# A change to a kernel

A Trainium2 kernel in raw Bass. Each change is traced through the code before it is run; then its result is given, and at the end why.

## The inputs

From the reference program:

~~~python
D_MODEL = 1024
BATCH = 1
SEQ = 256
DEPTH = 2
CTX_LEN = 256
GRID_W = 64
HEAD_DIM = 64
N_GROUPS = 4
GROUP_W = D_MODEL // N_GROUPS
MIX_W = N_GROUPS * GROUP_W
HEADS_PER_GROUP = GROUP_W // HEAD_DIM
CHUNK = 128
DIFF_D = HEAD_DIM // 2
NA_ROWS = 8
NA_COLS = 16
NA_QCOLS = 16
NA_KCOLS = 32
N_EXPERTS = 16
EXPERT_FF = D_MODEL
CAPACITY_FACTOR = 2
ROPE_BASE = 10000.0
EPS = 1e-6
DIFF_Q_BLOCK = 128
A_END = 2 * GROUP_W
B_END = A_END + GROUP_W
C_END = B_END + 3 * GROUP_W
IN_W = C_END + 3 * GROUP_W
N_MIXERS = 2
N_LRU_LAYERS = (DEPTH + 1) // 2
N_POOL_LAYERS = DEPTH // 2
D_FF = 11 * D_MODEL // 4
D_RNN = 5 * D_MODEL // 4
LRU_HEADS = 16
LRU_HEAD_DIM = D_RNN // LRU_HEADS
CONV_WIDTH = 4
LRU_C = 8.0
POOL_WINDOWS = (2, 4, 8, 16)
POOL_GROUPS = len(POOL_WINDOWS)
POOL_GROUP_DIM = D_MODEL // POOL_GROUPS
PLE_DIM = 256
RMS_EPS = 1e-6
_drawn_inputs = setup_inputs
def setup_inputs(seed=0):
    out = dict(first_inputs(seed))
    for name, value in second_inputs(seed + 1).items():
        if name != "x":
            out[name + "_2"] = value
    return out
def setup_inputs(seed=0):
    import zlib
    import numpy as np
    out = dict(_drawn_inputs(seed))
    spreads = {}
    factors = {'norm1_g': 5.895,
     'norm2_g': 5.801,
     'head_out_g': 4.436,
     'sgu_b': 199.858,
     'diff_qn_g': 8.0,
     'diff_kn_g': 8.0,
     'diff_lambda': 3.467,
     'na_qn_g': 8.0,
     'na_kn_g': 8.0,
     'na_rpb': 8.0,
     'lru_conv_b_2': 167.872,
     'lru_b_a_2': 200.0,
     'lru_b_x_2': 200.0,
     'pool_b_2': 56.217,
     'ple_norm_2': 194.432,
     'ffn1_norm_2': 8.0,
     'mix_norm_2': 5.462,
     'lru_w_a_2': 41.592,
     'lru_w_x_2': 23.392,
     'lru_a_param_2': 37.936,
     'pool_scale_2': 6.268,
     'ffn2_norm_2': 8.0,
     'lru_w_in_2': 8.0,
     'lru_conv_w_2': 8.0,
     'lru_w_out_2': 8.0,
     'ple_w_gate_2': 2.841}
    for name, (base, spread) in spreads.items():
        noise = np.random.default_rng([zlib.crc32(name.encode()), seed]).standard_normal(out[name].shape)
        drawn = base * np.exp(spread * noise) if base else spread * noise
        out[name] = jnp.asarray(drawn.astype(out[name].dtype))
    for name, factor in factors.items():
        out[name] = (out[name] * factor).astype(out[name].dtype)
    return out
~~~

## The kernel

This version passes the check below. Parts that the changes do not touch are left out, as marked.

~~~python
from contextlib import ExitStack
import math
import numpy as np
import concourse.bass as bass
from concourse import mybir
F32 = mybir.dt.float32
F32R = mybir.dt.float32r
BF16 = mybir.dt.bfloat16
ALU = mybir.AluOpType
ACT = mybir.ActivationFunctionType
AX = mybir.AxisListType.X
P = 128
D = 1024
KT = D // P
N = 256
LAYERS = 2
# ... lines 17 to 23 left out
EXPERTS = 16
# ... lines 25 to 38 left out
SLOTS = 7
SLOT = 4096
# ... lines 41 to 43 left out
        "b_a": 10, "b_x": 10, "a_param": 10, "pool_b": 8, "pool_scale": 8, "final_norm": 8}
VEC2_W = sum(VEC2.values())
ROWS = {"c_gain": 2 * DIFF, "c_gain_swapped": 2 * DIFF, "d_gain": 2 * HEAD, "lambda": 4 * DIFF}
ROWS_W = sum(ROWS.values())
CONST = {"ident": P, "slot_row": CAP, "slot_col": 1, "band_c": P // DIFF, "band_d": P // HEAD, "cos": 4 * DIFF, "sin": 4 * DIFF}
CONST_W = sum(CONST.values())
ATT = {"cs_d": 2 * P, "cos_n": 2 * N, "sin_n": 2 * N, "no_bias": N}
ATT_W = sum(ATT.values())
def columns(parts, name):
    at = 0
    for key, width in parts.items():
        if key == name:
            return slice(at, at + width)
        at += width
# ... lines 58 to 63 stand in the diff
    out = []
    for o in range(RT):
        first = o * P // LRU_HEAD * LRU_HEAD
        last = (o * P + P - 1) // LRU_HEAD * LRU_HEAD + LRU_HEAD - 1
        out += [(o, k) for k in range(first // P, last // P + 1)]
    return out
PAIRS = lru_pairs()
COUNTS = {
    "rows_loaded": 32, "cs_loaded": 16, "att_loaded": 16, "rel_bias_loaded": 16,
    "proj_done": 18, "proj_read_act": 14, "proj_read_dve": 4,
    "mix_squares": 3, "mix_sums": 3, "mix_std": 3, "c_normed": 1, "c_swapped": 2, "v_normed": 1, "qk_ready": 2,
    "qk_turned": 8, "qk_t_act": 4, "qk_t_dve": 4, "sgu_mixed": 1, "sgu_done": 1,
    "fourier_uv": 4, "uv_ready": 4, "fourier_done": 4, "fourier_read": 2,
    "c_bands": 16, "d_bands": 16, "c_scores": 32, "c_max": 32, "c_exp": 32, "c_weights": 16, "c_turned": 16, "c_wt": 16, "c_pv": 16, "c_out": 4,
    "d_scores": 16, "d_max": 16, "d_exp": 16, "d_turned": 16, "d_wt": 16, "d_pv": 16, "d_out": 16,
# ... lines 79 to 85 stand in the diff
}
SETUP = {"memsets": 1, "expand": 2, "lru_abs": 3, "lru_rate": 4}
def before(name, layer):
    return COUNTS[name] * layer
LAST_GROUP = 3 * KT
def proj_jobs(layer):
    tiles = range(4)
    own = range(4) if layer == 0 else range(2)
    if layer == 0:
        jobs = [(c, t, 0, 512, "act") for c in range(2) for t in own]
    else:
        jobs = [(c, t, 0, 512, "act") for c in range(2) for t in own]
        jobs += [(c, t, 256, 256, "act") for c in range(2) for t in (2, 3)]
# ... lines 99 to 102 left out
def build(nc, dram, out_t):
    ctx = ExitStack()
    with ctx:
# ... lines 106 to 108 left out
        def sem(name):
            if name not in sems:
                sems[name] = ctx.enter_context(nc.semaphore(name))
            return sems[name]
        def large(stack, suffix, dt):
            return [stack.enter_context(nc.sbuf_tensor(name + suffix, shape, dt)) for name, shape in (
                ("ring", [P, 4, SLOT]), ("ring_top", [P, SLOTS - 4, SLOT]), ("h_buf", [P, KT, 2 * N]), ("arena", [P, 16384]))]
# ... lines 116 to 118 left out
        x_res = sb("x_res", [P, KT, 2 * N])
# ... lines 120 to 138 left out
        def part(lo, hi):
            return arena[:, lo:hi]
# ... lines 141 to 183 left out
        spread_rows = h_flat_r[:, 3072:4096].rearrange("p (s w t) -> p s w t", s=2, w=2)
        aff_bc = part(6144, 7168).rearrange("p (g t) -> p g t", g=4)
        expand_in = part(8192, 8704)[0:64, :]
        def h_tok(l):
            at = arena_r[:, 10240:14336] if l == 0 else arena_r[:, 8192:10240]
            return at.rearrange("p (t f) -> p t f", f=D)
        h_tok_rest = [a.rearrange("p (t f) -> p t f", t=4) for a in (arena_r[:, 4096:6144], h_flat_r[:, 0:2048])]
        o_lat, o_ctx = part(6144, 7168), part(7168, 8192)
        def scatter(l):
            at = part(8192, 10240) if l == 0 else part(7168, 8192)
            return at.rearrange("p (s g t) -> p s g t", g=4, t=N)
        def gather(l):
            at = arena_r[:, 14336:16384] if l == 0 else arena_r[:, 5120:6144]
            return at.rearrange("p (t e s) -> p t e s", e=EXPERTS, s=CAP)
# ... lines 198 to 205 stand in the diff
        rstd2 = part(0, 256)
        sq_sum = part(256, 512)
        silu_f = part(512, 1536).rearrange("p (b f t) -> p b f t", b=2, f=2)
        hid_f = part(1536, 2560).rearrange("p (b f t) -> p b f t", b=2, f=2)
        hid = arena_r[:, 4608:4608 + FT * 2 * N].rearrange("p (f t) -> p f t", f=FT)
        down_f = part(15872, 16384).rearrange("p (b t) -> p b t", b=2)
        gate_f, proj_f = (part(a, a + KT * N).rearrange("p (d t) -> p d t", d=KT) for a in (4608, 6656))
        def proj_of(l):
            return proj_f if l else x_res[:, :, N:2 * N]
        l_gate = part(2560, 5120).rearrange("p (o t) -> p o t", o=RT)
        l_pad = part(5120, 5120 + RT * 260).rearrange("p (o t) -> p o t", o=RT)
        l_a = part(5120, 7680).rearrange("p (o t) -> p o t", o=RT)
        l_x = part(7760, 10320).rearrange("p (o t) -> p o t", o=RT)
# ... lines 219 to 255 left out
        scaled_before = [sum(KT * s for j, (_, s) in enumerate(norms[:i]) if not in_halves(j) and not by_token(j))
                         for i in range(len(norms) + 1)]
        NORM_END = scaled_before[-1]
        weights_used = sem("weights_used")
        slot_loaded = [[sem(f"slot_loaded{i}{j}") for j in "ab"] for i in range(SLOTS)]
        chunk_at = {}
        loads, halved = [], []
        def stream(key, *chunks):
            chunk_at[key] = len(loads)
            for dmas, floats in chunks:
                loads.append(dmas)
                halved.append(floats)
        PLAIN, HALVED = (1, 0), (1, SLOT)
        for l in range(LAYERS):
            if l == 0:
                stream(("ada", 0), *[PLAIN] * 4)
            stream(("w_in", l), HALVED, HALVED, HALVED, (2, SLOT), (1, KT * GROUP))
# ... lines 273 to 278 left out
            stream(("experts", l), *[PLAIN] * 6 * (EARLY_PLE + 1))
# ... lines 280 to 296 left out
        def expert_chunk(l, e):
            return chunk_at["experts", l] + 6 * e if e <= EARLY_PLE else chunk_at["expert", l, e]
        parts_of = [2 if n >= chunk_at["ffn", 0] and f else 1 for n, f in enumerate(halved)]
# ... lines 300 to 303 left out
        for l in range(LAYERS):
            for c in range(3, 6):
                parts_of[expert_chunk(l, EXPERTS - 1) + c] = 2
# ... lines 307 to 310 left out
        slot_of, rest_of = [], []
        slot_free, rest_free = [], []
        halved_before = []
        last_user, at = {}, 0
        for n, floats in enumerate(halved):
            halved_before.append(sum(p for f, p in zip(halved[:n], steps_of) if f > 0))
            if n in home_of:
                slot_of.append(None)
                rest_of.append(None)
                slot_free.append(0)
                rest_free.append(0)
                continue
            slots = [at % SLOTS, (at + 1) % SLOTS][:2 if floats else 1]
            at += len(slots)
            slot_of.append(slots[0])
            rest_of.append(slots[-1])
# ... lines 327 to 332 stand in the diff
            return in_ring(ring, ring_top, slot_of[n])
        def halves(n):
            return in_ring(ring_r, ring_top_r, rest_of[n]), in_ring(ring_r, ring_top_r, slot_of[n])
        def loaded(eng, n, j=0):
            if n in home_of:
                same = [a for key, a in HOMES.items() if key[0] == "ada" or home_of[n][0] == "experts"]
                eng.wait_ge(sem("homes_loaded"), 16 * sum(len(a) for a in same))
                return
            same = [m for m in range(n + 1) if slot_of[m] == slot_of[n] and j < parts_of[m]]
            eng.wait_ge(slot_loaded[slot_of[n]][j], 16 * sum(loads[m] for m in same))
        def piece(n, j):
            return slice(halved[n] * j // steps_of[n], halved[n] * (j + 1) // steps_of[n])
        def halve_lead(act, n, j=None):
            for i in range(steps_of[n]) if j is None else (j,):
                loaded(act, n, i * parts_of[n] // steps_of[n])
                act.wait_ge(weights_used, rest_free[n])
                at = piece(n, i)
                act.activation(halves(n)[0][:, at], slot(n)[:, at], ACT.Copy).then_inc(sem("chunk_lead"), 1)
        def halve_rest(dve, n, j=None):
            for i in range(steps_of[n]) if j is None else (j,):
# ... lines 353 to 355 left out
                dve.tensor_tensor(rest, slot(n)[:, at], lead, ALU.subtract).then_inc(sem("chunk_halved"), 1)
# ... lines 357 to 362 left out
        def _(sp):
            loaded = sem("setup_loaded")
            sp.dma_start(cond_in[:, :, :], dram["cond_t"]).then_inc(loaded, 16)
            sp.dma_start(x_res[:, :, :], dram["tokens"]).then_inc(loaded, 16)
            sp.dma_start(vec1[:, :, :], dram["vec1"]).then_inc(loaded, 16)
            sp.dma_start(const[:, :], dram["const"]).then_inc(loaded, 16)
            def later_tables():
                sp.dma_start(vec2[:, :], dram["vec2"]).then_inc(sem("tables_loaded"), 16)
                sp.dma_start(expand_in, dram["expand"]).then_inc(sem("tables_loaded"), 16)
                sp.dma_start(router_sb[:, :, :, :].rearrange("p l k e -> p l (k e)"), dram["router"])\
                    .then_inc(sem("tables_loaded"), 16)
                sp.dma_start(router_sum, dram["router_sum"]).then_inc(sem("tables_loaded"), 16)
            read_to = {}
            loaded_tables = []
            def tables(n):
                l = len(loaded_tables)
                if l == LAYERS or slot_free[n] <= chunk_at["w_in", l] + 4:
                    return
                loaded_tables.append(n)
                sp.wait_ge(sem("proj_done"), len(proj_jobs(l)) + before("proj_done", l))
                first = ATT["cs_d"]
                sp.dma_start(att[:, 0:first], dram["att"][:, 0:first]).then_inc(sem("cs_loaded"), 16)
                sp.dma_start(att[:, first:ATT_W], dram["att"][:, first:ATT_W]).then_inc(sem("att_loaded"), 16)
                sp.dma_start(rel_bias, dram["rel_bias"][l]).then_inc(sem("rel_bias_loaded"), 16)
            def head_tables(l):
                if l > 0:
                    sp.wait_ge(sem("qk_ready"), 2 + before("qk_ready", l - 1))
                    sp.wait_ge(sem("sgu_done"), 1 + before("sgu_done", l - 1))
                    sp.wait_ge(sem("moe_added"), LAST_GROUP + KT + before("moe_added", l - 1))
                sp.dma_start(rows[:, :], dram["rows"][l]).then_inc(sem("rows_loaded"), 16)
# ... lines 393 to 398 stand in the diff
                width //= parts_of[n]
                pieces = range(parts_of[n]) if pieces is None else pieces
                read_to[name] = at + P * width * len(pieces)
                lo += width * pieces[0]
                for j in pieces:
                    src = dram[name][at:at + P * width].rearrange("(p n) -> p n", p=P)
                    sp.dma_start(slot(n)[:, lo:lo + width], src).then_inc(slot_loaded[slot_of[n]][j], 16)
                    at += P * width
                    lo += width
            def load_home(name, l, c, array, at):
                src = dram[array][at:at + P * SLOT].rearrange("(p n) -> p n", p=P)
                width = SLOT // len(HOMES[name, l, c])
                for j, home in enumerate(HOMES[name, l, c]):
                    cols_ = src[:, width * j:width * j + width]
                    if len(home.shape) == 3:
                        cols_ = cols_.rearrange("p (k t) -> p k t", k=KT)
                    sp.dma_start(home, cols_).then_inc(sem("homes_loaded"), 16)
            def load_expert_home(c):
                e, which = divmod(c, 6)
                load_home("experts", 1, c, ("exp_gate", "exp_up", "exp_down")[which // 2],
                          P * SLOT * (2 * (EXPERTS + e) + which % 2))
            def ada(step):
                first = read_to.get("ada_w", 0)
                for j in range(4):
                    if chunk_at["ada", step] + j in home_of:
                        read_to["ada_w"] += P * SLOT
                    else:
                        load(chunk_at["ada", step] + j, "ada_w", SLOT)
                if step == 5:
                    sp.wait_ge(sem("d_pv"), len(units(0)))
                    load_home("ada", 5, 0, "ada_w", first)
            def ffn(i):
                n = chunk_at["ffn", i]
                for c in range(PAIRED):
                    load(n + c, "ffn_w", SLOT)
                for d in range(KT):
                    load(n + PAIRED + d, "ffn_w", FT * P)
            for l in range(LAYERS):
                n = chunk_at["w_in", l]
                if l == 0:
                    a = chunk_at["ada", 0]
                    load(n, "w_in", SLOT, pieces=(0,))
                    for i in range(2):
                        load(a + i, "ada_w", SLOT)
                    load(n, "w_in", SLOT, pieces=(1,))
                    for i in range(2, 4):
                        load(a + i, "ada_w", SLOT)
                    later_tables()
                else:
                    load(n, "w_in", SLOT)
                for i in range(1, 3):
                    load(n + i, "w_in", SLOT)
                head_tables(l)
                load(n + 3, "w_in", KT * GROUP)
                load(n + 3, "w_in", KT * GROUP, lo=KT * GROUP, first=False)
                load(n + 4, "w_in", KT * GROUP)
                if l == 0:
                    for step in range(1, 5):
                        ada(step)
                for i in range(2):
                    load(chunk_at["w_out", l] + i, "w_out", SLOT)
                if l == 0:
                    for step in range(5, 6):
                        ada(step)
                for e in range(EXPERTS):
# ... lines 464 to 473 stand in the diff
                        else:
                            load(expert_chunk(l, e) + c, name, SLOT)
                    if l and e == EARLY_PLE:
                        load(chunk_at["ple_proj", 0], "ple_w", 2 * D + 2 * N)
            for l in range(LAYERS):
                ffn(2 * l)
                if l == 0:
                    n = chunk_at["lru", 0]
                    for first, branch in ((n, D_RNN), (n + 5, 0)):
                        for i in range(0, RT, 4):
                            load(first + i // 4, "lru_w", D * min(4, RT - i))
                        if branch:
                            load(n + 3, "lru_w", P * len(PAIRS))
# ... lines 487 to 495 left out
                load(n, "ple_w", SLOT)
                load(n + 1, "ple_w", SLOT)
            for lo in (0, KT // 2):
                hi = lo + KT // 2
                sp.wait_ge(sem("norm_scaled"), NORM_END - KT + hi)
                sp.dma_start(out_t[:, N * lo:N * hi].rearrange("p (k t) -> p k t", k=KT // 2), h_buf[:, lo:hi, 0:N])\
                    .then_inc(sem("out_stored"), 16)
            sp.wait_ge(sem("out_stored"), 32)
        @block.gpsimd
        def _(pool):
            for l in range(LAYERS):
# ... lines 507 to 511 left out
                for u, (q, h) in enumerate(units(l)):
# ... lines 513 to 524 left out
                for u, (q, h) in enumerate(units(l)):
# ... lines 526 to 553 left out
        def norm_squares(act, i, added):
            width = norms[i][0]
            name, start, tiles = added
            for k in range(KT):
                if k % tiles == 0:
                    act.wait_ge(sem(name), start + k // tiles + 1)
                act.activation(squares(i)[:, k, 0:width], x_res[:, k, 0:width], ACT.Square).then_inc(sem("norm_squares"), 1)
# ... lines 561 to 569 left out
        def square(act, i, d):
            act.activation(squares(i)[:, d, :], x_res[:, d, 0:N], ACT.Square).then_inc(sem("norm_squares"), 1)
        def lead(act, d, gain):
            act.activation(h_lead[:, d, :], x_res[:, d, 0:N], ACT.Copy, scale=gain(d)).then_inc(sem("norm_led"), 1)
        def rest(dve, i, d, gain):
            dve.wait_ge(sem("norm_led"), KT * sum(in_halves(j) for j in range(i)) + d + 1)
            dve.scalar_tensor_tensor(h_rest[:, d, :], x_res[:, d, 0:N], gain(d), h_lead[:, d, :],
# ... lines 577 to 608 left out
        def first_scale(dve, link, rs, s, tiles):
            at = slice(N * s, N * s + N)
            for k in tiles:
                ins = dve.tensor_tensor(in_exact[:, k, at], x_res[:, k, at], rs[:, at], ALU.mult)
# ... lines 613 to 627 left out
        def norm_in_dve(dve, link, i, rs, gain, shift):
# ... lines 629 to 636 left out
            for j, (s, k) in enumerate(todo):
# ... lines 638 to 645 left out
                dve.scalar_tensor_tensor(in_exact[:, k, at], x_res[:, k, at], gain[:, k, s:s + 1], rs[:, at],
# ... lines 647 to 656 left out
        def tokens_of(l, j):
            s, which, a = j // 4, j // 2 % 2, j % 2
            return (which + s) % 2, 2 * s + a, (4, 5, 6, 1, 2, 3, 1, 2)[j]
        def turned_first(l):
            return 6 if l == 0 else 4
        def norm_tiles(dve, i, rs, gain, tiles):
            for k in tiles:
                for s in range(norms[i][1]):
                    lo = s * N
                    dve.scalar_tensor_tensor(h_buf[:, k, lo:lo + N], x_res[:, k, lo:lo + N], gain(k, s),
# ... lines 667 to 680 left out
        def _(pe):
            owed = [0]
            def release(mm):
                if owed[0]:
                    mm.then_inc(weights_used, owed[0])
# ... lines 686 to 707 left out
            def chunk(n):
                loaded(pe, n)
            def ada_products(step, pieces=range(KT // 2)):
# ... lines 711 to 714 left out
                for k in (2 * i + half for i in pieces for half in range(2)):
                    if k % 2 == 0:
                        chunk(n + k // 2)
                    for j in range(4):
                        at = 2048 * (k % 2) + 512 * j
                        c = n + k // 2
                        w = HOMES[home_of[c]][k % 2][:, 512 * j:512 * j + 512] if c in home_of else slot(c)[:, at:at + 512]
# ... lines 722 to 724 left out
                    if k % 2:
                        mm.then_inc(weights_used, 1)
            def first_ada_products(half, c):
# ... lines 728 to 730 left out
                chunk(n)
                for k in range(KT // 2 * c, KT // 2 * c + KT // 2):
                    for j in range(4):
                        at = 1024 * (k % 4) + 256 * j
                        mm = pe.matmul(ps[32 * j:32 * j + 32, 7, 256 * half:256 * half + 256], cond[:, k, :],
                                       slot(n)[:, at:at + 256], start=k == 0, stop=k == KT - 1)
                mm.then_inc(weights_used, 1)
# ... lines 738 to 821 left out
            def fourier_tokens(l, s):
# ... lines 823 to 828 left out
                for nt in range(2):
                    step = 0
                    for a in range(2):
                        for w, table in enumerate((cos_n, sin_n)):
# ... lines 833 to 845 left out
            def turn_qk(l, which, blocks):
                src = (qk_c, qk_d)[which]
                if which == 0:
                    for engine in ("act", "dve"):
                        pe.wait_ge(sem(f"proj_read_{engine}"), sum(j[4] == engine for j in proj_jobs(l)) + before(f"proj_read_{engine}", l))
                pe.wait_ge(sem("qk_ready"), which + 1 + before("qk_ready", l))
                for b in blocks:
                    for t in range(4 if l == 0 or b >= 2 else 2):
                        mm = pe.transpose(ps[:, b, P * t:P * t + P], src[:, t, P * b:P * b + P], ident)
# ... lines 855 to 857 left out
            def attention_c(l):
# ... lines 859 to 879 left out
                for u, (q, h) in enumerate(todo):
# ... lines 881 to 922 left out
            def attention_d(l):
# ... lines 924 to 936 left out
                for u, (q, h) in enumerate(todo):
# ... lines 938 to 1023 left out
            def token_logits(l, batch):
                if batch == 0:
                    pe.wait_ge(sem("router_scaled"), 1 + before("router_scaled", l))
                for s in range(2 if l == 0 else 1):
                    at = slice(N * s, N * s + N)
                    for k in range(4 * batch, 4 * batch + 4):
                        if s == 0:
                            pe.wait_ge(sem("mix_added"), k + 1 + before("mix_added", l))
                        mm = pe.matmul(ps[32 * (k % 4):32 * (k % 4) + EXPERTS, 0, at], router_scaled[:, s, k, :], x_res[:, k, at],
# ... lines 1033 to 1042 left out
            def turn_tokens(l, j):
                half, t, bank = tokens_of(l, j)
                for k in range(4):
                    mm = pe.transpose(ps[:, bank, P * k:P * k + P], x_res[:, 4 * half + k, P * t:P * t + P], ident)
# ... lines 1047 to 1053 left out
                    release(pe.matmul(out, squares(i)[:, 0, own], mean_col[:, :], start=True, stop=False))
                    mm = pe.matmul(out, squares(i)[:, KT - 1, own], mean_col[:, :], start=False, stop=True)
                mm.then_inc(sem("norm_mean"), 1)
            def route(l):
                tiles = 4 if l == 0 else 2
                streams = tiles // 2
                rows_ = 48 if l == 0 else 16
                token_logits(l, 1)
                token_means(l)
                sum_logits(l)
                pe.wait_ge(sem("mix_added"), KT + before("mix_added", l))
                first = 3 if l == 0 else turned_first(l)
                for j in range(first):
                    turn_tokens(l, j)
# ... lines 1068 to 1074 stand in the diff
                    ada_products(5, range(3))
                if l:
                    stay_busy(3, 31)
                pe.wait_ge(sem("slots"), 1 + before("slots", l))
# ... lines 1079 to 1085 stand in the diff
                    stay_busy(3, 2)
                gather_half(l, 0)
            def gather_half(l, half):
                streams = 2 if l == 0 else 1
                banks = 4 * streams
                if half:
                    pe.wait_ge(sem("gather_ready"), streams + 1 + before("gather_ready", l))
                    pe.wait_ge(sem("moe_added"), KT + before("moe_added", l))
                    if l:
                        pe.wait_ge(sem("ple_proj_copied"), 4)
                for b in range(banks):
                    s, pair = divmod(b, 4)
                    if half == 0 and b == 4:
                        for j in (6, 7):
# ... lines 1100 to 1128 left out
            def spread_group(l, s):
                pe.wait_ge(sem("setup_made"), SETUP["expand"])
                pe.wait_ge(sem("spread_rows"), s + 1 + before("spread_rows", l))
                if s:
                    pe.wait_ge(sem("scatter_ready"), s + before("scatter_ready", l))
                for g in range(4):
                    mm = pe.matmul(ps[:, 4 + g, :], expand[:, P * g:P * g + P],
                                   spread_rows[0:64, s, :, :].rearrange("p w t -> p (w t)"), start=True, stop=True)
                mm.then_inc(sem("spread"), 1)
# ... lines 1138 to 1142 left out
                        pe.wait_ge(sem("moe_added"), KT * g + d - 3 + before("moe_added", l))
                    for s in range(streams):
                        mm = pe.matmul(ps[:, moe_bank(l, g, d), N * s:N * s + N], (o_lat, o_ctx)[s][:, P * d:P * d + P],
                                       scatter(l)[:, s, g, :], start=True, stop=True)
                    mm.then_inc(sem("moe_out"), 1)
            def expert_product(out, stationary, c, at, start, stop):
                if c not in home_of:
                    mm = pe.matmul(out, stationary, slot(c)[:, at:at + 512], start=start, stop=stop)
                    release(mm)
                    return mm
                homes = HOMES[home_of[c]]
                j, at = divmod(at, SLOT // len(homes))
                if len(homes[j].shape) == 2:
# ... lines 1156 to 1161 stand in the diff
                hid_t = hid_exp_t[:, 0:8 * m].rearrange("p (j h m) -> p j h m", j=4, h=2)
                for e in range(EXPERTS):
                    g, j = divmod(e, 4)
                    n = expert_chunk(l, e)
                    if e % 8 == 0:
                        pe.wait_ge(sem("picked_act"), 2 * streams * (e // 8 + 1) + before("picked_act", l))
                        pe.wait_ge(sem("picked_dve"), 2 * streams * (e // 8 + 1) + before("picked_dve", l))
                    xe = picked_of(l)[:, e % 8, :, :]
                    for which in range(2):
                        for k in range(KT):
                            c = n + 2 * which + k // 4
                            if k % 4 * parts_of[c] % 4 == 0:
                                loaded(pe, c, k % 4 // 2)
                            if k == 0 and which == 0 and e:
                                pe.wait_ge(sem("exp_silu"), e + before("exp_silu", l))
                            if k == 0 and which == 1 and e:
                                pe.wait_ge(sem("exp_hid"), e + before("exp_hid", l))
                            for half in range(2):
# ... lines 1180 to 1185 stand in the diff
                            spread_group(l, which)
                        elif e == 0 and which:
                            spread_group(l, 0)
                    if j == 0 and g:
                        scatter_group(l, g - 1)
                    if e == 7:
                        gather_half(l, 1)
                    pe.wait_ge(sem("exp_hid"), e + 1 + before("exp_hid", l))
                    for b in range(4):
                        mm = pe.transpose(ps[:, 2, P * b:P * b + P], hid_exp[:, P * b:P * b + P], ident)
                    mm.then_inc(sem("exp_turned"), 1)
                    pe.wait_ge(sem("exp_hid_t"), e + 1 + before("exp_hid_t", l))
                    if e:
                        pe.wait_ge(sem("o_read"), 2 * e + before("o_read", l))
                    for k in range(KT):
                        c = n + 4 + k // 4
                        if k % 4 * parts_of[c] % 4 == 0:
                            loaded(pe, c, k % 4 // 2)
                        for half in range(2):
# ... lines 1205 to 1210 stand in the diff
                        early_ple()
                scatter_group(l, 3)
            def early_ple():
                w = slot(chunk_at["ple_proj", 0])
                p = w[:, 2 * D:2 * D + 2 * N].rearrange("p (k t) -> p k t", k=2)
                loaded(pe, chunk_at["ple_proj", 0])
                pe.wait_ge(sem("moe_added"), KT + before("moe_added", 1))
                for d in range(KT):
                    for k in range(2):
                        at = D * k + P * d
                        mm = pe.matmul(ps[:, 4 + d // 2, N * (d % 2):N * (d % 2) + N], w[:, at:at + P], p[:, k, :],
                                       start=k == 0, stop=k == 1)
                    if d % 2:
# ... lines 1224 to 1284 left out
            def pool_map(g):
                w = slot(chunk_at["pool", 0])
                pe.wait_ge(sem("pool_gained"), 2 * g + 2)
                pe.wait_ge(sem("ffn_added"), 2 * KT + max(2 * g + 2, 4 + g + 1))
                for t in range(2):
                    for k in (2 * g, 2 * g + 1):
                        mm = pe.matmul(ps[:, 4 + g, N * t:N * t + N], x_res[:, k, P * t:P * t + P],
# ... lines 1292 to 1304 left out
            def lru(norm):
# ... lines 1306 to 1330 left out
                chunk(n + 3)
                chunk(n + 4)
                pe.wait_ge(sem("lru_read_dve"), 6)
                def gate_out(o, which):
                    return ps[:, 3 + o % 4, N * which:N * which + N]
                def own_tile(o):
# ... lines 1337 to 1340 left out
                    for which in range(2):
                        mm = pe.matmul(gate_out(o, which), slot(n + 3 + which)[:, at:at + P], l_x[:, o, :],
                                       start=which == 0, stop=False, skip_group_check=True)
                        release(mm)
                    return mm
                def shared_head(o, which):
                    upper, lower = (P * PAIRS.index(pair) for pair in ((o, o + 1), (o + 1, o)))
                    w = slot(n + 3 + which)
                    mm = pe.matmul(gate_out(o, which)[P // 2:P], w[:, upper + P // 2:upper + P], l_x[:, o + 1, :],
                                   start=False, stop=True, skip_group_check=True)
                    under = pe.matmul(gate_out(o + 1, which)[0:P // 2], w[:, lower:lower + P // 2], l_x[:, o, :],
# ... lines 1352 to 1354 left out
                for o in range(RT):
                    if o + 1 < RT:
                        mm = own_tile(o + 1)
                    if (o, o + 1) in PAIRS:
                        for which in range(2):
                            mm, under = shared_head(o, which)
# ... lines 1361 to 1393 left out
            def pooling():
                window = slot(chunk_at["pool", 0])[:, KT * GROUP:]
# ... lines 1396 to 1450 left out
            for l in range(LAYERS):
# ... lines 1452 to 1476 left out
                experts(l)
# ... lines 1478 to 1488 left out
            for j, d in enumerate(PLE_ORDER):
# ... lines 1490 to 1495 left out
        def _(act):
# ... lines 1497 to 1501 left out
            def ada_group(step):
                act.wait_ge(weights_used, chunk_at["ada", step] + 4)
                act.activation(ada_rows(step), ps[:, 7, :], ACT.Copy).then_inc(sem("ada_rows"), 1)
            def first_ada(half):
                act.wait_ge(weights_used, chunk_at["ada", 0] + 2 * half + 2)
                own = slice(256 * half, 256 * half + 256)
                act.activation(ada_rows(0)[:, own], ps[:, 7, own], ACT.Copy).then_inc(sem("ada_rows"), 1)
            def projection(l, chunks, tiles=range(4)):
                for j, (c, t, lo, width, engine) in enumerate(proj_jobs(l)):
# ... lines 1511 to 1524 left out
            def qk_stats(l):
# ... lines 1526 to 1534 left out
                src = qk_c.rearrange("p t f -> p (t f)").rearrange("p (g w e) -> p g w e", w=2, e=8)
                dst = swapped.rearrange("p (g w e) -> p g w e", w=2, e=8)
                for w in range(2):
                    act.activation(dst[:, :, w, :], src[:, :, 1 - w, :], ACT.Copy).then_inc(sem("c_swapped"), 1)
# ... lines 1539 to 1552 left out
            def read_qk_t(l, which, blocks):
                for b in blocks:
                    act.wait_ge(sem("qk_turned"), (b + 1 if which == 0 else 5 + D_TURNS.index(b)) + before("qk_turned", l))
                    width = 512 if l == 0 or b >= 2 else N
                    act.activation(qk_t[:, b, 0:width], ps[:, b, 0:width], ACT.Copy).then_inc(sem("qk_t_act"), 1)
            def attention_c(l):
# ... lines 1559 to 1575 left out
                for u, (q, h) in enumerate(todo):
# ... lines 1577 to 1682 left out
            def experts(l):
                m = 2 * CAP if l == 0 else CAP
                streams = m // CAP
                act.wait_ge(sem("spread_rows"), streams + before("spread_rows", l))
                for e in range(EXPERTS):
                    g, j = divmod(e, 4)
                    first = expert_chunk(l, e)
                    act.wait_ge(weights_used, first + 2)
                    act.activation(hid_exp[0:2 * m, :], ps[0:2 * m, 0, :], ACT.Silu).then_inc(sem("exp_silu"), 1)
                    if l and e == EARLY_PLE + 1:
                        ple_copies(0)
                    if e == 0:
                        for s in range(streams):
                            act.wait_ge(sem("spread"), s + 1 + before("spread", l))
                            act.activation(aff_bc, ps[:, 4:8, 0:N], ACT.Copy).then_inc(sem("aff_copied"), 1)
# ... lines 1698 to 1703 left out
                    act.wait_ge(weights_used, first + 6)
# ... lines 1705 to 1796 left out
            def pool_gains():
                n, gain = chunk_at["pool", 0], norm_gain("mix_norm", 1)
                loaded(act, n)
                for k in range(KT):
                    w = slot(n)[:, GROUP * k:GROUP * k + GROUP]
                    act.activation(w, w, ACT.Copy, scale=gain(k)).then_inc(sem("pool_gained"), 1)
            def pool_biases():
                for d in range(4):
                    act.wait_ge(sem("pool_mapped"), d // 2 + 1)
                    x = x_res[:, d, 0:N]
# ... lines 1807 to 1874 left out
            for l in range(LAYERS):
# ... lines 1876 to 1936 left out
                experts(l)
# ... lines 1938 to 1960 left out
        def _(dve):
# ... lines 1962 to 2000 left out
            def gains(l, which):
                dst, at, name = ((gain1, KT, "norm1_g"), (gain2, 4 * KT, "norm2_g"))[which]
# ... lines 2003 to 2029 left out
            def projection(l):
                for j, (c, t, lo, width, engine) in enumerate(proj_jobs(l)):
# ... lines 2032 to 2035 left out
            def group_sums(l, i, src, lo, n, width):
                dve.wait_ge(sem("mix_squares"), i + 1 + before("mix_squares", l))
                dve.tensor_reduce(mix_ss[:, lo:lo + n], src.rearrange("p (g d) -> p g d", d=width), AX, ALU.add)\
                    .then_inc(sem("mix_sums"), 1)
            def qk_norms(l):
# ... lines 2041 to 2053 left out
                for t in range(4):
                    for src, table in ((qk_c[:, t, :], rope_cos), (sw[:, t, :], rope_sin)):
                        v = src.rearrange("p (w g d) -> p w g d", w=2, d=DIFF)
# ... lines 2057 to 2091 left out
            def read_qk_t(l, which, blocks):
                for b in blocks:
                    dve.wait_ge(sem("qk_turned"), (b + 1 if which == 0 else 5 + D_TURNS.index(b)) + before("qk_turned", l))
                    width = 512 if l == 0 or b >= 2 else N
                    dve.tensor_copy(qk_t[:, b, 0:width], ps[:, b, 0:width]).then_inc(sem("qk_t_dve"), 1)
            def attention_c(l):
# ... lines 2098 to 2125 left out
                for u, (q, h) in enumerate(todo):
# ... lines 2127 to 2206 left out
            def merge(l):
# ... lines 2208 to 2211 left out
                for d in range(KT):
# ... lines 2213 to 2223 left out
                    for s in range(streams):
                        x = x_res[:, d, N * s:N * s + N]
# ... lines 2226 to 2228 left out
            def route(l):
# ... lines 2230 to 2244 left out
                dve.wait_ge(sem("norm_std"), 2 * l + 2)
                dve.reciprocal(tok_rstd[:, 0:tiles], tok_rstd[:, 0:tiles]).then_inc(sem("tok_rstd"), 1)
                dve.wait_ge(sem("tok_rstd"), 1 + before("tok_rstd", l))
                dve.wait_ge(sem("logits"), 5 + before("logits", l))
                link(dve.tensor_tensor(lg, raw, bc(tok_rstd[:, 0:tiles], EXPERTS), ALU.mult))
                link(dve.tensor_tensor(by_stream, by_stream, bc_mid(of_shift, 2), ALU.add))
                link(dve.tensor_reduce(r_max[:, 0:tiles], lg, AX, ALU.max))
                dve.tensor_tensor(lg, lg, bc(r_max[:, 0:tiles], EXPERTS), ALU.subtract).then_inc(sem("logits_shifted"), 1)
                if l == 0:
                    link(dve.memset(aff_t[0:48, :], 0.0))
                dve.wait_ge(sem("logits_exp"), 1 + before("logits_exp", l))
                link(dve.tensor_reduce(r_sum[:, 0:tiles], lg, AX, ALU.add))
                link(dve.reciprocal(r_sum[:, 0:tiles], r_sum[:, 0:tiles]))
# ... lines 2258 to 2264 stand in the diff
                for r in range(CAP // 8):
                    link(dve.max(top8[0:rows_, :], src[0:rows_, :]))
                    link(dve.match_replace(work[0:rows_, :], top8[0:rows_, :], src[0:rows_, :], -1.0))
                    src = work
                link(dve.tensor_scalar(slot_id[0:rows_, :], work[0:rows_, :], -1.0, None, ALU.is_equal))
                ones = bass.AP(one_col[0:rows_, :].tensor, one_col[0:rows_, :].offset, [list(one_col[0:rows_, :].ap[0]), [0, N]])
                link(dve.tensor_tensor_scan(cum[0:rows_, :], ones, slot_id[0:rows_, :], 0.0, ALU.mult, ALU.add))
                dve.tensor_tensor(slot_id[0:rows_, :], cum[0:rows_, :], slot_id[0:rows_, :], ALU.mult).then_inc(sem("slots"), 1)
                def one_hots(lo, hi, s):
                    for t in (2 * s, 2 * s + 1):
                        ins = dve.tensor_tensor(gather(l)[:, t, lo:hi, :], bc(slot_tokens[:, t, lo:hi], CAP), bc_mid(slot_row, hi - lo),
# ... lines 2276 to 2282 stand in the diff
                    ins = dve.tensor_copy(slot_tokens[:, 2 * s:2 * s + 2, :], turned[:, :, 32 * s:32 * s + EXPERTS])
                link(ins)
                one_hots(0, 8, 0).then_inc(sem("gather_ready"), 1)
                token_rest(3)
                if l == 0:
                    token_rest(4)
                    token_rest(5)
                    ada_group(5)
                    one_hots(0, 8, 1).then_inc(sem("gather_ready"), 1)
                    pick(l, 0, (1, 3))
                    token_rest(6)
                    token_rest(7)
                    pick(l, 0, (5, 7))
# ... lines 2296 to 2300 left out
                for s in range(streams):
                    aff, rows_of = aff_t[32 * s:32 * s + EXPERTS, :], spread_rows[:, s, :, :]
# ... lines 2303 to 2305 left out
                    link(dve.tensor_copy(rows_of[0:EXPERTS, 0, :], aff))
                    link(dve.tensor_copy(rows_of[0:EXPERTS, 1, :], slot_id[32 * s:32 * s + EXPERTS, :]))
                    dve.tensor_tensor(rows_of[32:32 + EXPERTS, 0, :], aff, rows_of[0:EXPERTS, 0, :], ALU.subtract)\
                        .then_inc(sem("spread_rows"), 1)
# ... lines 2310 to 2319 left out
            def spread_out(l, s):
                dve.wait_ge(sem("aff_copied"), s + 1 + before("aff_copied", l))
# ... lines 2322 to 2325 left out
            def moe_add(l, g, tiles=range(KT)):
                for d in tiles:
                    dve.wait_ge(sem("moe_out"), KT * g + d + 1 + before("moe_out", l))
                    for s in range(2 if l == 0 else 1):
                        x = x_res[:, d, N * s:N * s + N]
# ... lines 2331 to 2333 left out
            def experts(l):
                m = 2 * CAP if l == 0 else CAP
                streams = m // CAP
                for e in range(EXPERTS):
                    g, j = divmod(e, 4)
                    first = expert_chunk(l, e)
                    if e == 0 and l == 0:
                        spread_out(l, 0)
                    dve.wait_ge(sem("exp_silu"), e + 1 + before("exp_silu", l))
                    dve.wait_ge(weights_used, first + 4)
# ... lines 2344 to 2355 left out
                    dve.wait_ge(weights_used, first + 6)
# ... lines 2357 to 2381 left out
            def ffn_add(i, d):
                y, x = down_f[:, d % 2, :], x_res[:, d, 0:N]
# ... lines 2384 to 2438 left out
            def lru():
# ... lines 2440 to 2495 left out
                def add(d):
                    dve.wait_ge(sem("lru_summed"), d + 1)
                    x = x_res[:, d, 0:N]
# ... lines 2499 to 2509 left out
            def pooling():
                def add_bias(d):
                    dve.wait_ge(sem("pool_mapped"), d // 2 + 1)
                    x = x_res[:, d, 0:N]
# ... lines 2514 to 2528 left out
                for d in range(KT):
# ... lines 2530 to 2532 left out
                    x = x_res[:, d, 0:N]
# ... lines 2534 to 2541 left out
            def ple(l, norm, gain, following):
# ... lines 2543 to 2553 left out
                def add(j):
# ... lines 2555 to 2557 left out
                    y, x = gate_f[:, lo:hi, :], x_res[:, lo:hi, 0:N]
# ... lines 2559 to 2592 left out
            for l in range(LAYERS):
# ... lines 2594 to 2651 left out
                experts(l)
# ... lines 2653 to 2679 left out
            for k in range(KT):
                ins = dve.tensor_scalar(h_buf[:, k, 0:N], x_res[:, k, 0:N], final[:, k:k + 1], None, ALU.mult)
# ... lines 2682 to 2727 left out
def host_layout(a):
# ... lines 2729 to 2760 left out
    def ffn_pieces(i):
        l, which = divmod(i, 2)
        gate, up, down = (a[f"ffn{which + 1}_w_{w}_2"][l] for w in ("gate", "up", "down"))
# ... lines 2764 to 2821 left out
def kernel(**inputs):
# ... lines 2823 to 2827 left out
    dram = {k[3:]: nc.dram_tensor(k, v.shape, F32, kind="ExternalInput").ap() for k, v in arrays.items()}
    out_t = nc.dram_tensor("out_t", (P, KT * N), F32, kind="ExternalOutput").ap()
    build(nc, dram, out_t)
    r = run_bass_kernel_spmd(nc, [arrays], core_ids=[0])
    return np.ascontiguousarray(r.results[0]["out_t"].reshape(P, KT, N).transpose(2, 1, 0).reshape(N, D))[None]
~~~

## The check

Each version is built for the chip and then run in the instruction-level simulator with its race detector on. The run must end, and the outputs must be finite and agree with the reference within bounds. A version can fail by a data race, a semaphore race, a deadlock, NaN or inf, wrong values, a read of memory that it has not written, or a refusal by the build. The simulator fills memory that was never written with NaN and refuses most reads of bytes that still belong to an earlier tile.

## Change 1, to the kernel above

~~~diff
--- before.py
+++ after.py
@@ -58,6 +58,7 @@
     raise KeyError(name)
 EARLY_PLE = 5
 D_TURNS = (0, 2, 1, 3)
+FREED_BY_QUARTERS = ((0, 1, 2), (0, 1, 4, 5))
 W_OUT_UNITS = (9, 10, 11, 12)
 ADA_UNITS = (1, 2, 3, 4, 8, 9, 10, 11)
 def lru_pairs():
@@ -79,7 +80,7 @@
     "y_squares": 5, "y_sums": 5, "y_std": 4, "y_normed": 4, "y_turned": 8, "y_t": 8, "y_rest": 8, "mix_out": 8, "mix_added": 8,
     "mix_squares_added": 1, "tok_rstd": 1, "logits": 5, "logits_shifted": 1, "logits_exp": 1,
     "h_turned": 8, "h_tok_lead": 8, "h_tok_rest": 8,
-    "aff": 1, "route_turned": 2, "slots": 1, "spread_rows": 2, "spread": 2, "aff_copied": 2,
+    "aff": 1, "turned_or_quarter_used": 11, "slots": 1, "spread_rows": 2, "spread": 2, "aff_copied": 2,
     "gather_ready": 3, "scatter_ready": 2, "gathered": 16, "picked_act": 8, "picked_dve": 8,
     "exp_silu": 16, "exp_hid": 16, "exp_turned": 16, "exp_hid_t": 16, "o_read": 32,
     "moe_out": 32, "moe_added": 32, "router_scaled": 1,
@@ -198,8 +199,8 @@
         HOMES = {
             ("ada", 5, 0): [part(8192, 10240), part(14336, 16384)],
             ("experts", 1, 3): [part(14336, 16384), part(6144, 8192)],
-            ("experts", 1, 8): [part(2048, 4096), x_res[:, :, N:2 * N]],
-            ("experts", 1, 9): [part(10240, 14336)],
+            ("experts", 1, 14): [part(2048, 4096), x_res[:, :, N:2 * N]],
+            ("experts", 1, 15): [part(10240, 14336)],
         }
         hid_exp, hid_exp_t = h_flat[:, 2048:2560], h_flat[:, 2560:3072]
         h_lead, h_rest = h_buf_r[:, :, 0:N], h_buf_r[:, :, N:2 * N]
@@ -327,6 +328,13 @@
             slot_free.append(last_user.get(slots[0], -1) + 1)
             rest_free.append(last_user.get(slots[-1], -1) + 1)
             last_user.update({i: n for i in slots})
+        quarters_used = {}
+        for l in range(LAYERS):
+            for i, c in enumerate(FREED_BY_QUARTERS[l]):
+                n = expert_chunk(l, 0) + c
+                m = next(m for m in range(n + 1, len(loads)) if slot_of[m] == slot_of[n])
+                loads[m] = 4
+                quarters_used[m] = 2 + 3 * i + before("turned_or_quarter_used", l)
         def in_ring(low, top, i):
             return low[:, i, :] if i < 4 else top[:, i - 4, :]
         def slot(n):
@@ -393,6 +401,18 @@
                 sp.dma_start(sgu_t, dram["sgu_t"][l]).then_inc(sem("rows_loaded"), 16)
             def load(n, name, width, lo=0, first=True, pieces=None):
                 at = read_to.get(name, 0)
+                if n in quarters_used:
+                    quarter = SLOT // 4
+                    src = dram[name][at:at + P * SLOT].rearrange("(p n) -> p n", p=P)
+                    for k in range(4):
+                        if k < 3:
+                            sp.wait_ge(sem("turned_or_quarter_used"), quarters_used[n] + k + 1)
+                        else:
+                            sp.wait_ge(weights_used, slot_free[n])
+                        sp.dma_start(slot(n)[:, quarter * k:quarter * k + quarter], src[:, quarter * k:quarter * k + quarter])\
+                            .then_inc(slot_loaded[slot_of[n]][0], 16)
+                    read_to[name] = at + P * SLOT
+                    return
                 if first and slot_free[n]:
                     sp.wait_ge(weights_used, slot_free[n])
                 tables(n)
@@ -464,10 +484,10 @@
                     for c in range(6):
                         if l and e == 0 and c == 4:
                             sp.wait_ge(sem("fourier_done"), 2 + before("fourier_done", 1))
-                            load_expert_home(8)
+                            load_expert_home(14)
                             sp.wait_ge(sem("d_pv"), len(units(1)) + before("d_pv", 1))
                             load_expert_home(3)
-                            load_expert_home(9)
+                            load_expert_home(15)
                         name = ("exp_gate", "exp_up", "exp_down")[c // 2]
                         if expert_chunk(l, e) + c in home_of:
                             read_to[name] += P * SLOT
@@ -1068,7 +1088,7 @@
                 pe.wait_ge(sem("aff"), 1 + before("aff", l))
                 for t in range(tiles):
                     mm = pe.transpose(ps[0:EXPERTS, 0, P * t:P * t + P], logit[:, EXPERTS * t:EXPERTS * t + EXPERTS], ident)
-                mm.then_inc(sem("route_turned"), 1)
+                mm.then_inc(sem("turned_or_quarter_used"), 1)
                 for j in range(first, turned_first(l)):
                     turn_tokens(l, j)
                 if l == 0:
@@ -1079,7 +1099,7 @@
                 for a in range(2):
                     mm = pe.transpose(ps[:, 0, 48 * a:48 * a + rows_], slot_id[0:rows_, P * a:P * a + P],
                                       ident[0:rows_, 0:rows_])
-                mm.then_inc(sem("route_turned"), 1)
+                mm.then_inc(sem("turned_or_quarter_used"), 1)
                 if l == 0:
                     ada_products(5, (3,))
                 if l:
@@ -1156,6 +1176,9 @@
                     return pe.matmul(out, stationary, homes[j][:, at:at + 512], start=start, stop=stop)
                 return pe.matmul(out.rearrange("p (a n) -> p a n", a=2), stationary, homes[j][:, at // N:at // N + 2, :],
                                  start=start, stop=stop)
+            def quarter_used(l, chunk, k, mm):
+                if chunk in FREED_BY_QUARTERS[l] and k % 4 < 3:
+                    mm.then_inc(sem("turned_or_quarter_used"), 1)
             def experts(l):
                 m = 2 * CAP if l == 0 else CAP
                 streams = m // CAP
@@ -1180,6 +1203,7 @@
                                 at = D * (k % 4) + 512 * half
                                 mm = expert_product(ps[half * m:half * m + m, which, :], xe[:, k, :], c, at,
                                                     k == 0, k == KT - 1)
+                            quarter_used(l, 6 * e + 2 * which + k // 4, k, mm)
                             if k % 4 == 3:
                                 mm.then_inc(weights_used, 1)
                         if e == 0 and l == 0:
@@ -1205,6 +1229,7 @@
                             at = D * (k % 4) + 512 * half
                             mm = expert_product(ps[half * m:half * m + m, 3, :], hid_t[:, k % 4, k // 4, :], c, at,
                                                 k == 0, k == KT - 1)
+                        quarter_used(l, 6 * e + 4 + k // 4, k, mm)
                         if k % 4 == 3:
                             mm.then_inc(weights_used, 1)
                     if l and e == EARLY_PLE:
@@ -2258,7 +2283,7 @@
                 dve.tensor_tensor(lg, lg, bc(r_sum[:, 0:tiles], EXPERTS), ALU.mult).then_inc(sem("aff"), 1)
                 token_rest(0)
                 token_rest(1)
-                dve.wait_ge(sem("route_turned"), 1 + before("route_turned", l))
+                dve.wait_ge(sem("turned_or_quarter_used"), 1 + before("turned_or_quarter_used", l))
                 for s in range(streams):
                     link(dve.tensor_copy(aff_t[32 * s:32 * s + EXPERTS, :], ps[0:EXPERTS, 0, N * s:N * s + N]))
                 src = aff_t
@@ -2276,7 +2301,7 @@
                                                 ALU.is_equal)
                     return ins
                 token_rest(2)
-                dve.wait_ge(sem("route_turned"), 2 + before("route_turned", l))
+                dve.wait_ge(sem("turned_or_quarter_used"), 2 + before("turned_or_quarter_used", l))
                 turned = ps[:, 0, 0:96].rearrange("p (a r) -> p a r", a=2)
                 dve.wait_ge(sem("h_turned"), turned_first(l) + before("h_turned", l))
                 for s in range(streams):
~~~

### Trace

1. Hunks in order.
   - `FREED_BY_QUARTERS` names expert chunks 0,1,2 (layer 0) and 0,1,4,5 (layer 1).
   - `route_turned: 2` becomes `turned_or_quarter_used: 11`.
   - The expert homes move from chunks 8, 9 to 14, 15, with the same memory.
   - `quarters_used` is filled, and `loads[m] = 4` is set for each slot's next user.
   - `load` gains a quarter path with an early return.
   - SP home calls become 14 and 15.
   - Two PE transposes increment the renamed semaphore.
   - `quarter_used` adds PE increments in gate/up and down products.
   - Two DVE waits are renamed.

2. Which chunks become m? `stream(("experts", l), *[PLAIN] * 6 * (EARLY_PLE + 1))` gives 36 plain chunks, each one slot of 7. In layer 0 none of these is a home, so chunks 0, 1, 2 are followed in their slots by 7, 8, 9. In layer 1, chunk 3 is a home and takes no slot. With a as the first slot, chunks 0,1,2,4,5,6,7 take a..a+6 and 8,9,10,11,12 take a..a+4. The next users of 0,1,4,5 are therefore 8,9,11,12. The search tests only `slot_of`, so could it skip a halved chunk's `rest_of`? Every chunk in between is plain, so each m is the immediate next user, and `slot_free[m]` is n+1.

3. Semaphore values, layer 0. The two transposes give 1 and 2. At e=0, which=0, k=0,1,2 give 3,4,5 and k=4,5,6 give 6,7,8. At which=1, k=0,1,2 give 9,10,11. Chunk 3 (k=4..7 of up) is not listed. The total is 11, which matches COUNTS. `quarters_used` is 2, 5, 8 for chunks 7, 8, 9, so SP waits 3,4,5, then 6,7,8, then 9,10,11.

4. Layer 1 starts at 11. Transposes give 12 and 13; chunk 0 gives 14..16, chunk 1 17..19, chunk 4 20..22, chunk 5 23..25. `2 + 3 * i + 11` is 13, 16, 19, 22, and adding k+1 meets each run exactly. The layer adds 14 rather than 11, but `before` is never asked here for a layer 2. For e≥1 the argument is at least 6, so nothing further matches.

5. Can a different increment meet a wait? All come from PE matmuls and transposes, and the Trainium skill (TensorE page) states that MATMULs start and complete in program order. DVE waits 1, 2, then 12, 13. Value 12 cannot arrive before the layer 1 transpose because layer 0 ends at 11. The DVE and SP waits share an ordered sequence from one engine.

6. Does an increment cover the bytes overwritten? Gate and up read `at = D * (k % 4) + 512 * half`, width 512, so k reads floats 1024(k%4)..1024(k%4)+1023. The quarter is SLOT//4 = 1024. `quarter_used` stands after the half loop, so mm is the half=1 product and half=0 is earlier in order. Down uses the same `at`. The fourth quarter waits `weights_used >= slot_free[n]`, incremented at k%4==3. So each overwrite follows its reads.

7. Could two then_incs on one mm be a problem? The quarter increment occurs at k%4<3 and `weights_used` at 3, so these two never share an instruction. `release(mm)` may add an owed increment. Within a slot chunk the half=0 product calls it first; the line that clears `owed` is left out, so whether it is then zero cannot be shown, though `release` followed by `mm.then_inc(weights_used, 1)` already puts such an instruction through both calls.

8. Load count. `loaded` sums `loads` over the slot's chunks, now with 4 for m, and four DMAs each add 16 to `slot_loaded[...][0]`. Chunk 7 thus asks for 64 more than the previous user. Can m's early quarters satisfy PE's wait for n before n has landed? Quarter 0 is issued only after n's k=0 product, which comes after PE passed `loaded` for n. Can partial increments pass the wait for m? Only the full sum passes, and the user after m is issued after m's `weights_used`. This respects the DMA page's warning about two in-flight DMAs on one semaphore.

9. The DRAM side: `(p n)` over P*SLOT with column slices of 1024. The old path with one part used the same `(p n)` with width SLOT. The visible rule sets two parts only for halved chunks from the ffn on and for the last expert's c 3..5; lines 300-303 and 307-310 are left out. For one part the data agree, and `read_to` advances by P*SLOT either way.

10. The early return skips `tables(n)`. Is a table load lost? `tables` fires at the first n with `slot_free[n] > chunk_at["w_in", l] + 4`. In layer 0 the ada chunks after w_in wrap the ring long before the experts. In layer 1, w_in's chunk 4 uses two slots; its first slot returns after five more slots. Whether w_out takes two or four, expert 0 (five slotted chunks) reaches it. The first skipped call is expert chunk 8, later than that. Both table loads have been issued.

11. Homes. `divmod(14, 6)` is (2, 2): exp_up at 2*(16+2)+0. 15 gives which=3, at +1. Both are up chunks of expert 2, like 8 and 9 of expert 1. The loop adds P*SLOT to `read_to["exp_up"]` for each. `expert_product` splits 14 at 2048 and reads `x_res[:, at//N : +2, N:2N]`, with at//N in 0..6, legal. The filling of `home_of` is left out.

12. The homes must now survive from e=1 to e=2. Who writes 2048:4096, x_res N:2N or 10240:14336 in that span? Printed layer 1 writers: `aff_bc` at 6144, `scatter(1)` at 7168:8192, `o_lat` at 6144:7168, gather(1) at 5120:6144, hid in h_flat. Layer 1 `moe_add` touches stream 0 only. `gather_half(l, 1)` comes at e=7 and `early_ple` after e=5. None reaches the homes. The bodies of `picked_of` and DVE `experts` are left out; picks for experts 0..7 are finished before e=0, because PE waits `picked_act` and `picked_dve` there.

13. Deadlock. At c==4 SP waits `fourier_done` and `d_pv`, unchanged. It then loads chunks 4..7 through slots freed as before. Chunk 8 waits for expert 0's k=0 product, which needs chunk 0, already issued. Chunk 11 waits for chunk 4's products, which need 4 and chunk 3's home, both issued earlier. Every wait points to earlier work. Chunks 8 and 9 now need ring slots, but those are 0's and 1's.

14. Weighing: no printed line leads to a race, a wrong count or a missing load. The riskiest new access is the DMA of quarter 0 of chunk 8 over chunk 0 while PE still reads chunk 0's later quarters; `sp.wait_ge(sem("turned_or_quarter_used"), quarters_used[n] + k + 1)` at 14 closes it. What remains is the longer home lifetime against unprinted writers. The forecast is a pass.

Verdict before the run: it passes the check (chance of passing: 87 in 100).

### Result

The version passed the check.

## Why change 1 passed

A near version failed with a data race:

~~~text
RaceCondition: Single-core race (core 0)
WRITE(ring) without proper synchronization with prior op READ(ring) which is PE instruction #1474, but this WRITE is only synchronized with PE instructions through #1473. The current op is SDMA packets on HWDGE queue of SP (qSPDynamicHW) engines 0,1,2,3,4,5,6,7,8,9,10,11,12,13,14,15 (#64 on engine 0).
Prior Instruction I-2810 :  PE Matmult wait:S[exp_silu]>=1 out=[dt.float32@ps_set:[[4096, 64], [1, 512]]] in=[dt.float32@ring_set+4096:[[16384, 128], [1, 512]], dt.float32@arena_set+512:[[16384, 128], [1, 64]]] start_tensor_calc=True stop_tensor_calc=False tile_size=(128, 64) tile_position=(0, 0) 
[cut]
~~~

From that version to this one:

~~~diff
--- before.py
+++ after.py
@@ -332,5 +332,5 @@
         for l in range(LAYERS):
             for i, c in enumerate(FREED_BY_QUARTERS[l]):
-                n = expert_chunk(l, c)
+                n = expert_chunk(l, 0) + c
                 m = next(m for m in range(n + 1, len(loads)) if slot_of[m] == slot_of[n])
                 loads[m] = 4
~~~

The map from chunk to semaphore value could most easily have broken. `quarter_used(l, 6 * e + 2 * which + k // 4, k, mm)` signals chunks counted inside the layer, and those listed all belong to expert 0. The wait must therefore guard the next user of that same chunk's slot, which `n = expert_chunk(l, 0) + c` gives. In layer 0, chunks 0, 1 and 2 are followed by 7, 8 and 9, and SP waits for 3..5, 6..8 and 9..11.

The near version used `expert_chunk(l, c)`. For c=1 that is chunk 6, whose slot passes to chunk 13, while the waits stayed 6..8, set by reads of chunk 1. The message shows a WRITE(ring) against PE #1474, a matmul with `wait:S[exp_silu]>=1`, `start_tensor_calc=True` and 64 columns. That is expert 1's first gate product, a read of chunk 6. SP was ordered only through #1473. Likely this came from chunk 12's `weights_used` wait, which covers chunk 5, the last of expert 0. The write is likely chunk 13's first quarter.

The deciding rule comes from the code and the message: a quarter may be overwritten only after a wait that covers its reader. The TensorE page's in-order completion of MATMULs makes one increment cover the earlier half.

On a chip. No chip run of this version is shown, and a pass in the simulator leaves that open.

The trace in hindsight. The forecast was right. Step 2, with steps 3, 4 and 6, decided it: each listed chunk is paired with its slot's immediate next user, its own values and the bytes read. The recount holds: layer 0 ends at 11, and layer 1 adds 14 to reach 25. Steps 7, 9, 11 and 12 rested partly on left-out lines: the clearing of `owed`, the remaining `parts_of` rules, the filling of `home_of`, and the writers hidden in `picked_of` and DVE `experts`. The pass settles these doubts for the simulator.

To carry over. When a ring slot is released in pieces through a counted semaphore, check that the chunk whose reads raise the count is the chunk whose slot successor waits on it. Compute both indices for the second list entry, since the first can agree by accident.
